# A change to a kernel

A Trainium2 kernel in raw Bass. Each change is traced through the code before it is run; then its result is given, and at the end why.

## The inputs

From the reference program:

~~~python
D_MODEL = 1024
BATCH = 1
SEQ = 256
DEPTH = 2
HEAD_DIM = 64
ROT_DIM = HEAD_DIM // 4
ROPE_THETA = 500000.0
EPS = 1e-6
Q_BLOCK = 128
A_HEADS = 4
IDX_HEADS = 8
IDX_DIM = 64
INDEX_TOPK = 256
B_HEADS = 4
MOBA_BLOCK = 256
MOBA_TOPK = 3
MOBA_Q_CHUNK = 16
C_HEADS = 4
C_VDIM = 2 * HEAD_DIM
D_FF = 2816
WIDTH_A = A_HEADS * HEAD_DIM
WIDTH_B = B_HEADS * HEAD_DIM
WIDTH_C = C_HEADS * C_VDIM
MIX_WIDTH = WIDTH_A + WIDTH_B + WIDTH_C
IN_SPLITS = (A_HEADS * HEAD_DIM, HEAD_DIM, HEAD_DIM, IDX_HEADS * IDX_DIM, IDX_DIM, IDX_HEADS,
             B_HEADS * HEAD_DIM, B_HEADS * HEAD_DIM, B_HEADS * HEAD_DIM,
             C_HEADS * 2 * HEAD_DIM, C_HEADS * 2 * HEAD_DIM, C_HEADS * C_VDIM,
             D_MODEL, D_MODEL, D_MODEL)
IN_WIDTH = sum(IN_SPLITS)
GDN_HEADS = 8
GDN_DK = 128
GDN_DV = 128
GDN_CONV = 4
CHUNK = 64
CNV_CH = 1024
CNV_K = 31
W_Q = GDN_HEADS * GDN_DK
W_K = GDN_HEADS * GDN_DK
W_V = GDN_HEADS * GDN_DV
W_Z = GDN_HEADS * GDN_DV
W_BETA = GDN_HEADS
def setup_inputs(seed=0):
    out = dict(first_inputs(seed))
    for name, value in second_inputs(seed + 1).items():
        if name != "x":
            out[name + "_2"] = value
    return out
def setup_inputs(seed=0):
    import zlib
    import numpy as np
    out = dict(_drawn_inputs(seed))
    spreads = {}
    factors = {'ffn1_norm_pre_2': 3.247,
     'ffn1_norm_post_2': 4.784,
     'mix_norm_post_2': 3.25,
     'gdn_norm_w_2': 11.846,
     'cnv_pw1_b_2': 4.087,
     'cnv_ln_g_2': 9.733,
     'cnv_ln_b_2': 4.214,
     'ffn2_norm_pre_2': 4.865,
     'ffn2_norm_post_2': 20.233,
     'cnv_b_o_2': 7.399}
    for name, (base, spread) in spreads.items():
        noise = np.random.default_rng([zlib.crc32(name.encode()), seed]).standard_normal(out[name].shape)
        drawn = base * np.exp(spread * noise) if base else spread * noise
        out[name] = __import__('jax').numpy.asarray(drawn.astype(out[name].dtype))
    for name, factor in factors.items():
        out[name] = (out[name] * factor).astype(out[name].dtype)
    return out
~~~

## The kernel

This version passes the check below. Parts that the changes do not touch are left out, as marked.

~~~python
import itertools
import math
from contextlib import ExitStack
import numpy as np
import concourse.bass as bass
from concourse import mybir
F32 = mybir.dt.float32
F32R = mybir.dt.float32r
I32 = mybir.dt.int32
ALU = mybir.AluOpType
ACT = mybir.ActivationFunctionType
AX = mybir.AxisListType
P = 128
D = 1024
KB = D // P
S = 256
QT = S // P
LAYERS = 2
WIDE = 14852
DFF = 2816
FB = DFF // P
# ... lines 22 to 27 left out
SLOTS = 4
SLOT = 1024
AHEAD = SLOTS - 1
# ... lines 31 to 43 stand in the diff
BEHIND = ("M6", "M2")
BLOCK = 4 * 512
FFN_LOADED = [not any(at <= i < at + PAIR_SLOTS for at in PAIR_AT) for i in range(FFN_TILES)]
# ... lines 47 to 60 left out
T1 = 2 * FFN_TILES + 4 * 7 + 2 * 12 + 16
T2 = 2 * FFN_TILES + 2 * 32 + 24
LOADED = []
for mixer in (T1 - 2 * FFN_TILES, T2 - 2 * FFN_TILES):
    LOADED += LAYERS * (FFN_LOADED + [True] * mixer + FFN_LOADED)
TILE_OF_LOAD = [i for i, loaded in enumerate(LOADED) if loaded]
# ... lines 67 to 73 left out
BANK_OF = {"VC": 0, "SA": 2, "QI": 0, "VB": 2, "BB": 0, "QC": 2, "KC": 0}
# ... lines 75 to 88 left out
    def __init__(self, sem, plan, name, env, once=False):
        self.sem, self.names, self.env, self.count, self.once = sem, [], env, 0, once
        self.plan = plan.setdefault(name, [])
    def did(self, event):
        if event not in self.names:
            self.names.append(event)
        assert not self.plan or self.plan[self.count % len(self.plan)] == event, event
        self.count += 1
        return 1
    def at(self, event, lay=None):
        if event not in self.plan:
            self.env.missing.append((self, event))
            return 1
        lay = 0 if self.once else self.env.lay if lay is None else lay
        return lay * len(self.plan) + self.plan.index(event) + 1
class Tiles:
# ... lines 105 to 110 left out
    def turn(self, i=0):
        return self.number(i) // SLOTS + 1
# ... lines 113 to 122 left out
def program(nc, a, out, plan):
    env = Env()
    counted = bool(plan)
    env.lay, env.missing = 0, []
    tracks = {}
    with ExitStack() as ctx:
# ... lines 129 to 143 left out
        sq = sb("sq", [KB, S])
        rstd = sb("rstd", [2, 2 * S])
        act2 = sb("act2", [2, QT, CHUNK])
        post = sb("post", [D])
# ... lines 148 to 168 left out
        W = sb("W", [WIDE])
# ... lines 170 to 199 left out
        first = {n: [track(f"first_{n}_{e}") for e in ("products", "scalar", "vector", "pool")] for n in names}
        first["ffn"] = [track(f"first_ffn_{e}") for e in ("products", "scalar", "vector")]
        second = {n: [track(f"second_{n}_{e}") for e in ("products", "scalar", "vector", "pool")] for n in
                  ("norm", "mix", "delta", "conv")}
        second["ffn"] = [track(f"second_ffn_{e}") for e in ("products", "scalar", "vector")]
        blocks_in = {n: sem(f"weight_block_loaded_{n}") for n in ("b11", "b12", "b21", "b22")}
# ... lines 206 to 209 left out
        def bank(b, at=0, to=512):
            return PS[:, b, at:to]
# ... lines 212 to 244 left out
        low_of = {n: lows[:, i * BLOCK:(i + 1) * BLOCK] for i, n in enumerate(raw)}
        raw["t3"], low_of["t3"] = raw["b12"], low_of["b12"]
        raw["t4"], low_of["t4"] = sq.rearrange("p k s -> p (k s)"), low_t4
        off[0] += 4 * S
# ... lines 249 to 255 stand in the diff
            def ld(dst, src):
                q.dma_start(dst, src, allow_slow_non_contiguous=dst.shape[0] == 8).then_inc(signal, 16)
# ... lines 258 to 291 left out
        def load_parts(sp, t, parts):
            if t.load() >= SLOTS:
                before = TILE_OF_LOAD[t.load() - SLOTS]
# ... lines 295 to 305 left out
            return w2d.rearrange("(k p) n -> p k n", p=P)
# ... lines 307 to 313 stand in the diff
            dst = raw[name].rearrange("p (k n) -> p k n", k=4)
            sp.dma_start(dst[:, :, 0:CHUNK], gate[:, ks, c:c + CHUNK]).then_inc(blocks_in[name], 16)
            sp.dma_start(dst[:, :, CHUNK:2 * CHUNK], up[:, ks, c:c + CHUNK]).then_inc(blocks_in[name], 16)
        def load_ffn(sp, t, ff, tag, lay, gate, up, down, mixer, before, between):
            def tile(c, kp):
                dst = slot(t.load_slot()).rearrange("p (k n) -> p k n", k=2)
# ... lines 320 to 354 stand in the diff
        def load_ba(sp, lay):
# ... lines 356 to 372 left out
        def _(sp):
            load_x(sp, 0)
            before = None
            for lay in range(LAYERS):
                t = Tiles(lay * T1)
                for half in range(2):
# ... lines 379 to 385 left out
                    def between(last=lay == LAYERS - 1 and half == 1):
                        if last:
                            load_params2(sp)
# ... lines 389 to 395 stand in the diff
                for half in range(2):
                    if half == 1:
                        w = kmajor(a["mix_w_in_2"][lay])
                        for n_, (name, c, n) in enumerate(MIX2_TILES):
# ... lines 400 to 405 left out
                    w = kmajor(a[f"ffn{half + 1}_w_in_2"][lay])
                    def between(lay=lay, half=half):
                        load_post(sp, stage2(lay, 2 * half), lay, f"ffn{half + 1}_norm_post_2")
                        if half == 0:
# ... lines 410 to 416 stand in the diff
                q, h = b // 2, slice(b % 2 * HALF, b % 2 * HALF + HALF)
# ... lines 418 to 465 left out
        half = [slice(b * HD, (b + 1) * HD) for b in range(2)]
# ... lines 467 to 477 left out
        def three(o, w, x, start, stop):
            first_ = mm(o, w[0], x[0], start=start, stop=False, skip_group_check=True)
            mm(o, w[0], x[1], start=False, stop=False, skip_group_check=True)
            return first_, mm(o, w[1], x[0], start=False, stop=stop, skip_group_check=True)
        def wblk(s, i, lo=0, hi=P):
            return wh[:, s, i * P + lo:i * P + hi], wl[:, s, i * P + lo:i * P + hi]
        def xblk(k, lo=0, hi=S):
            return xh[:, k, lo:hi], xl[:, k, lo:hi]
# ... lines 486 to 488 left out
        def high(e, t, n=1):
            for _ in range(n):
                e.wait_ge(landed[t.load_slot()], t.landed())
                e.wait_ge(used, t.number() + 1)
                dst, src = part_views(t, wh)
                act_(dst, src, ACT.Copy).then_inc(hi_ready, 1)
                t.k += 1
        def low(e, t, n=1, engine=None):
            for _ in range(n):
                e.wait_ge(hi_ready, t.number() + 1)
                dst, src = part_views(t, wl)
                (engine or v_).tensor_tensor(dst, src, part_views(t, wh)[0], ALU.subtract).then_inc(lo[t.slot()], 1)
                t.k += 1
        def low_ready(pe, t, i=0):
            pe.wait_ge(lo[t.slot(i)], t.turn(i) + 1)
# ... lines 504 to 520 left out
        def low_sum(e, t, n, half=None):
# ... lines 522 to 556 left out
        v_ = nc.vector
        def pe_down(pe, t, b0, tiles, rhs, ready, sig, middle=None, halves=False):
            tr, name = sig
            def part(i, c, ms, frees):
                for n, m in enumerate(ms):
                    one, ins = three(acc(m, b0), wblk(t.slot(i), m), rhs(c), c == 0 and m % 2 == 0, c == tiles - 1)
                    if n == 0 and frees:
                        one.then_inc(used, 1)
# ... lines 565 to 589 left out
        def pe_down_tok(pe, t, tiles, lhs, ready, sig, by_half=False, between=lambda: None, inner=lambda: None,
                        before=lambda c: None):
            tr, name = sig
            def part(i, c, q, frees, hs=(0, 1)):
                s_ = t.slot(i)
                for h in hs:
                    w = [z[:, s_, h * HALF:(h + 1) * HALF] for z in (wh, wl)]
                    one, ins = three(bank(2 * q + h), lhs(c, q), w, c == 0, c == tiles - 1)
                    if h == hs[0] and frees:
                        one.then_inc(used, 1)
# ... lines 600 to 646 left out
        def pe_sum_product(pe, t, ff, tag, p, n, part, start):
# ... lines 648 to 651 left out
            for k in range(4):
                at = slice(k % 2 * HALF, (k % 2 + 1) * HALF)
                lows_ = wp[:, k // 2, t.slot(u + 1), at] if n in BEHIND else low_of[RAW_OF[n]][:, k * HALF:(k + 1) * HALF]
                one, ins = three(bank(SUM_BANKS[n]), part(k), (wp[:, k // 2, t.slot(u), at], lows_), start and k == 0, k == 3)
                if k == 0:
                    one.then_inc(used, 2 if n in ("M3", "M4") else 1)
            ins.then_inc(ff[0].sem, ff[0].did(f"{tag}.{n}.{p}"))
        def pe_ffn(pe, t, ff, s, tag, first_at, by_half=False, between=lambda: None, down_at=None, inner=lambda: None):
            def turn(c):
                for q in range(QT):
                    pe.wait_ge(ff[2].sem, ff[2].at(f"{tag}.h{c}.{q}"))
                if c:
                    pe.wait_ge(ff[2].sem, ff[2].at(f"{tag}.hl{TURN_ORDER[TURN_ORDER.index(c) - 1]}"))
                for j in range(2):
                    for q in range(QT):
                        o = j * S + q * P
                        ins = nc.tensor.transpose(bank(4, o, o + P), act2[:, c % 2, q, j * P:(j + 1) * P], ident[:])
                ins.then_inc(ff[0].sem, ff[0].did(f"{tag}.ht{c}"))
            def gate_up(c, kp, q, i, frees):
                for kk in range(2):
                    k = 2 * kp + kk
# ... lines 673 to 698 stand in the diff
                return lambda k: (sums_h[i][:, k, q * P:(q + 1) * P], sums_l[i][:, k, q * P:(q + 1) * P])
            def two_chunks(p):
                product = lambda n, part, start=False: pe_sum_product(pe, t, ff, tag, p, n, part, start)
                product("M1", x_part(0, 0), True)
# ... lines 703 to 710 stand in the diff
                product("M3", sum_part(1, 0))
                pe.wait_ge(ff[1].sem, ff[1].at(f"{tag}.u2s.{p}"))
                product("M7", sum_part(0, 1))
                product("M2", x_part(4, 0), True)
                pe.wait_ge(ff[2].sem, ff[2].at(f"{tag}.c22.{p}"))
                product("M4", x_part(4, 1))
                t.k += PAIR_SLOTS
            for q in range(QT):
                for kp in range(4):
                    if q == 0:
                        low_ready(pe, t, kp)
                    gate_up(0, kp, q, kp, (kp == 0) if q == 0 else (kp > 0))
# ... lines 723 to 745 stand in the diff
                    down_at(c)
            pe_down_tok(pe, t, FB, hblk, ready, (ff[0], tag + ".dn"), by_half, between, inner, before)
        def pe_mix1(pe, t, tr, so, s, lay):
            def values(name, n, q, m, i, frees):
                for kk in range(2):
# ... lines 751 to 754 left out
                    one, ins = three(bank(BANK_OF[name] + q, 0, n), xblk(k, q * P, (q + 1) * P), w, k == 0, k == KB - 1)
                    if kk == 0 and frees:
                        one.then_inc(used, 1)
                return ins
            g = [0]
            def gate(between=lambda: None):
                k = g[0]
                g[0] += 1
                if k >= 2:
                    pe.wait_ge(so[1].sem, so[1].at(f"gate{k - 2}"))
                else:
                    pe.wait_ge(tr[2].sem, tr[2].at("y.QC"))
                for m in range(2):
                    low_ready(pe, t)
                    for j in range(2):
                        for k2 in range(4):
                            one, ins = three(bank(2 + k % 2, j * S, (j + 1) * S), wblk(t.slot(), 2 * k2 + j), xblk(4 * m + k2),
                                             (m, j, k2) == (0, 0, 0), (m, k2) == (1, 3))
                            if j == 0 and k2 == 0:
                                one.then_inc(used, 1)
# ... lines 775 to 777 left out
                ins.then_inc(so[0].sem, so[0].did(f"gate{k}"))
            def turn(name):
                c = TURNED.index(name)
                if name != "QI":
                    pe.wait_ge(tr[2].sem, tr[2].at("y." + name))
                if name in ("SA", "QI"):
                    pe.wait_ge(tr[1].sem, tr[1].at("cp.KI" if name == "SA" else "cp.QI"))
                if c:
                    pe.wait_ge(tr[1].sem, tr[1].at("hd." + TURNED[c - 1]))
                for i in range(4):
                    for q in range(QT):
                        o = i % 2 * S + q * P
                        ins = nc.tensor.transpose(bank(4 + i // 2, o, o + P), ybuf[:, c % 2, q, i * P:(i + 1) * P], ident[:])
                ins.then_inc(tr[0].sem, tr[0].did("t." + name))
# ... lines 792 to 804 left out
            def after(name, m):
                if (name, m) == ("QI", 2):
                    turn("SA")
                elif (name, m) == ("VB", 2):
                    turn("QI")
                elif (name, m) == ("BB", 0):
                    index(0)
                elif (name, m) == ("QC", 0):
                    index(2)
                elif (name, m) == ("QC", 2):
                    turn("BB")
                elif (name, m) == ("KC", 0):
                    index(4)
                elif (name, m) == ("KC", 2):
                    turn("QC")
# ... lines 820 to 983 left out
            def sums(j):
                n = j // 2
                pe.wait_ge(m2[1].sem, m2[1].at(f"l2sq{n}"))
                if j == 4:
                    pe.wait_ge(m2[1].sem, m2[1].at("btok"))
                else:
                    pe.wait_ge(m2[2].sem, m2[2].at(f"l2n{j - 1}"))
                mm(bank(4), ones, sqp(2 * (n % 2) + j % 2), start=True, stop=True).then_inc(
                    m2[0].sem, m2[0].did(f"l2s{j}"))
# ... lines 993 to 1023 left out
        def pe_delta(pe, t):
# ... lines 1025 to 1039 left out
            def turn(l, c, src):
                for h in range(4):
                    for r in half:
                        ins = mm(PS[r, 3 + 2 * c, h * HD:(h + 1) * HD], src[c][r, h, :], ident[r, r], start=True, stop=True)
                did(ins, f"{g}.tr{l}.{c}")
            for g in range(2):
# ... lines 1046 to 1085 left out
                pe.wait_ge(m2[1].sem, m2[1].at(f"silu{4 + g}"))
# ... lines 1087 to 1119 left out
                lo_, up = half
# ... lines 1121 to 1158 left out
            pe.wait_ge(cv[2].sem, cv[2].at("sq.all"))
# ... lines 1160 to 1167 left out
        def pe_setup(pe):
# ... lines 1169 to 1177 left out
            pe.wait_ge(params_in, N_PARAM)
            nc.tensor.transpose(bank(3, 0, SMALL), srow[0:SMALL, :], ident[0:SMALL, 0:SMALL]).then_inc(
# ... lines 1180 to 1186 stand in the diff
                        ins = nc.tensor.transpose(bank(6 + b, k * ROWS2, (k + 1) * ROWS2),
                                                  rows[0:ROWS2, (4 * b + k) * P:(4 * b + k + 1) * P],
                                                  ident[0:ROWS2, 0:ROWS2])
                    if b == 0:
# ... lines 1191 to 1197 stand in the diff
            pe.sem_inc(used, AHEAD)
            pe_setup(pe)
# ... lines 1200 to 1221 left out
        def act_rstd(e, tr, tag, src, scale, eps, n, i=0, ready=None, name=None):
# ... lines 1223 to 1232 left out
        def act_xh(e, s, q, ks, gain):
            for k in ks:
                e.wait_ge(xt_done, 8 * s + 4 * q + k // 2 + 1)
                act_(xh[:, k, q * P:(q + 1) * P], xt_bank(s, q, k), ACT.Identity, scale=gain(k)).then_inc(xh_made, 1)
        def act_sum(e, tr, name, col, src, spare, scale):
            act_(spare, src, ACT.Square, scale=scale, accum_out=ss[:, col:col + 1]).then_inc(tr[1].sem, tr[1].did(name))
        def act_root(e, tr, lay, made, tag, col, n=1, bias=None):
# ... lines 1240 to 1248 left out
        def act_post(e, tr, lay, tag, q, made, scale=1.0):
# ... lines 1250 to 1269 left out
        def act_mix_in(e, t, tr, s, gain, post=None):
# ... lines 1271 to 1285 left out
            else:
# ... lines 1287 to 1290 left out
                act_xh(e, s, 0, range(4, KB), gain)
                high(e, t, 1)
                stats(1)
                e.wait_ge(tr[1].sem, tr[1].at("mix.1.rstd"))
# ... lines 1295 to 1301 stand in the diff
                act_xh(e, s, 0, range(4), gain)
                high(e, t, 1)
                act_xh(e, s, 0, range(4, KB), gain)
# ... lines 1305 to 1330 left out
            def silu(c):
                for q in range(QT):
# ... lines 1333 to 1339 stand in the diff
                act_(act2[:, c % 2, q, :], src, ACT.Silu, scale=rs[:, q:q + 1]).then_inc(ff[1].sem, ff[1].did(f"{tag}.g{c}.{q}"))
            def turned(c):
                e.wait_ge(ff[0].sem, ff[0].at(f"{tag}.ht{c}"))
                act_(hh[:, 2 * c * S:(2 * c + 2) * S], bank(4), ACT.Copy).then_inc(
                    ff[1].sem, ff[1].did(f"{tag}.hh{c}"))
# ... lines 1345 to 1347 left out
            def sums_high():
                e.wait_ge(ff[2].sem, ff[2].at(f"{tag}.S4"))
                for i in range(2):
# ... lines 1351 to 1362 stand in the diff
                hi(p, "M2")
                hi(p, "M4")
                t.k += PAIR_SLOTS
# ... lines 1366 to 1375 left out
                silu_of(c, 1, bank(6, 0, CHUNK))
                high(e, t, 1)
# ... lines 1378 to 1417 stand in the diff
                return PS[:, BANK_OF[name]:BANK_OF[name] + 2, :]
            def square(name):
                n = NORMED[name]
                act_(sqh(TURNED.index(name) % 2, n), made(name)[:, :, 0:n], ACT.Square).then_inc(
                    tr[1].sem, tr[1].did("sq." + name))
# ... lines 1423 to 1486 left out
            def gate(parts=2):
# ... lines 1488 to 1490 left out
                e.wait_ge(so[0].sem, so[0].at(f"gate{k}"))
                act_(hidb(2 * k, 2), bank(2 + k % 2), ACT.Tanh, scale=0.5).then_inc(so[1].sem, so[1].did(f"gate{k}"))
# ... lines 1493 to 1552 left out
        def act_mix2(e, t):
            def silu(n):
                e.wait_ge(m2[2].sem, m2[2].at(f"q.{n}.{CTAPS - 1}.3"))
                z = heads[:, 4 * n:4 * n + 4, :]
                act_(z, z, ACT.Silu).then_inc(m2[1].sem, m2[1].did(f"silu{n}"))
# ... lines 1558 to 1566 left out
            def gated(num):
                e.wait_ge(m2[0].sem, m2[0].at(f"p.GLU_G{num}"))
                for b in range(4):
                    if num and b == 0:
                        e.wait_ge(m2[2].sem, m2[2].at(f"glu.{num - 1}.3"))
                    act_(gth[:, b, :], bank(2 + b // 2, b % 2 * S, (b % 2 + 1) * S), ACT.Tanh, scale=0.5,
                         bias=env.g2[:, 4 * num + b, B_G:B_G + 1]).then_inc(m2[1].sem, m2[1].did(f"gth.{num}.{b}"))
# ... lines 1574 to 1614 left out
        def act_delta(e, t, last_silu):
# ... lines 1616 to 1650 left out
            for g in range(2):
# ... lines 1652 to 1665 left out
                def blocks(b, n):
                    return bank(b, 0, 4 * n).rearrange("p (h n) -> p h n", h=4)
                for l in range(1, 6):
                    for c in range(QT):
                        wp(f"{g}.m{l}.{c}")
                        act_(m1n[c], blocks(2 + 2 * c, 32), ACT.Copy).then_inc(dl[1].sem, dl[1].did(f"{g}.mc{l}.{c}"))
                        if l > 1:
                            wp(f"{g}.tr{l - 1}.{c}")
                            act_(Uc[c], blocks(3 + 2 * c, HD), ACT.Copy).then_inc(dl[1].sem, dl[1].did(f"{g}.U{l - 1}.{c}"))
# ... lines 1675 to 1678 left out
                for c in range(QT):
                    wp(f"{g}.m6.{c}")
                    act_(m1[c][half[1]], blocks(2 + 2 * c, HD)[half[1]], ACT.Copy).then_inc(
# ... lines 1682 to 1703 left out
                if g == 1:
                    for k in range(4):
                        e.wait_ge(cv[2].sem, cv[2].at(f"cent{k}"))
                        act_(lnsq[k], blk2(conv, k), ACT.Square).then_inc(cv[1].sem, cv[1].did(f"ln.sq{k}"))
# ... lines 1708 to 1756 left out
            for k in range(KB):
                bo = env.g2[:, k, B_O:B_O + 1]
                act_(sq[:, k, :], hidb(KB + k), ACT.Identity, scale=bo, bias=bo).then_inc(m2[1].sem, m2[1].did(f"bo{k}"))
# ... lines 1760 to 1768 left out
        def _(e):
# ... lines 1770 to 1786 left out
            def cols2_made():
# ... lines 1788 to 1793 left out
            for lay in range(LAYERS):
# ... lines 1795 to 1799 left out
                act_ffn(e, t, first["ffn"], tr, s, "f0", lambda k: g1[:, k, 0:1], None, decays if lay == 0 else lambda: None,
                        1, angles if lay == 0 else lambda c: None)
# ... lines 1802 to 1808 stand in the diff
            for lay in range(LAYERS):
# ... lines 1810 to 1815 left out
                def post_of(tag, track_, made, scale=1.0, by_half=False, lay=lay):
                    at = lambda b: (track_.sem, track_.at(f"{made}.{b}", lay))
# ... lines 1818 to 1824 left out
                act_ffn(e, t, ff, tr, s + 2, "f1", lambda k: g2[:, k, G_F2:G_F2 + 1], post_of("pmix", mx[0], "out", 0.5),
                        more=0 if lay == LAYERS - 1 else 1)
                post = post_of("pf1", ff[0], "f1.dn")
# ... lines 1828 to 1837 left out
        def dve_xl(e, s, q, ks, gain):
            for k in ks:
                at = slice(q * P, (q + 1) * P)
                e.wait_ge(xh_made, part_of(s, q, k // 2 * 2 + 1))
                v_.scalar_tensor_tensor(xl[:, k, at], xt_bank(s, q, k), gain(k), xh[:, k, at], ALU.mult, ALU.subtract).then_inc(
                    xl_made, 1)
        def dve_parts(e, tr, dst, src, highs, made, name, blocks=range(4)):
            for b in blocks:
                e.wait_ge(tr[1].sem, tr[1].at(f"{made}{b}"))
                v_.tensor_tensor(blk2(dst, b), blk2(src, b), blk2(highs, b), ALU.subtract).then_inc(
                    tr[2].sem, tr[2].did(f"{name}{b}"))
        def low_merged(e, tr, b):
            e.wait_ge(tr[1].sem, tr[1].at(f"mh{b}"))
            v_.tensor_tensor(blk2(xl, b), bank(4 + b), blk2(xh, b), ALU.subtract).then_inc(tr[2].sem, tr[2].did(f"ml{b}"))
        def dve_post(e, tr, tag, loaded, lay, by_half=False):
            def gained(q):
                if q == 0:
                    e.wait_ge(post_in, loaded)
                for b in (2 * q, 2 * q + 1):
                    e.wait_ge(tr[1].sem, tr[1].at(f"{tag}.ss1.{b % 2}" if by_half and q else f"{tag}.ss{q}", lay))
                    v_.tensor_tensor(bank(b), bank(b), post[:, b % 2 * HALF:(b % 2 + 1) * HALF], ALU.mult).then_inc(
# ... lines 1859 to 1866 left out
        def dve_residual(e, track_, made, lay):
            def added(q):
                for b in (2 * q, 2 * q + 1):
                    e.wait_ge(track_.sem, track_.at(f"{made}.{b}", lay))
# ... lines 1871 to 1892 left out
        def dve_ffn(e, t, ff, tr, s, tag, gain, update=None, midway=lambda: None, chunk=lambda c: None):
# ... lines 1894 to 1917 left out
            dve_xl(e, s, 1, range(KB), gain)
# ... lines 1919 to 1925 stand in the diff
                v_.scalar_tensor_tensor(g_, src, rs[:, q:q + 1], g_, ALU.mult, ALU.mult).then_inc(
                    ff[2].sem, ff[2].did(f"{tag}.h{c}.{q}"))
            def turned(c):
                e.wait_ge(ff[1].sem, ff[1].at(f"{tag}.hh{c}"))
                at = slice(2 * c * S, (2 * c + 2) * S)
                v_.tensor_tensor(hl[:, at], bank(4), hh[:, at], ALU.subtract).then_inc(
                    ff[2].sem, ff[2].did(f"{tag}.hl{c}"))
# ... lines 1933 to 1958 stand in the diff
            def block1(p):
                e.wait_ge(blocks_in["b11"], blocks_landed(s, p))
                e.wait_ge(blocks_in["b12"], blocks_landed(s, p))
                block(p, "t1", "b12", "b11")
            def block2(p):
                e.wait_ge(blocks_in["b22"], blocks_landed(s, p))
                own(f"T1.{p}")
                block(p, "t2", "b22", "t1")
            def block3(p):
                own(f"T2.{p}")
                block(p, "t3", "b22", "b12")
            def block4(p):
                e.wait_ge(blocks_in["b21"], blocks_landed(s, p))
                if p == 0:
                    own("sl1")
                else:
                    e.wait_ge(ff[0].sem, ff[0].at(f"{tag}.M4.{p - 1}"))
                block(p, "t4", "b21", "t2")
            def low_whole(p, n, unread):
                own(f"{unread}.{p}")
                low_sum(e, t, n).then_inc(lo[t.slot(SUM_OF[n])], 1)
            def low_behind(n, half):
                low_sum(e, t, n, half).then_inc(lo[t.slot(SUM_OF[n] + half)], 1)
            def summed(p, dst, a_, b_, product, copy, name):
# ... lines 1983 to 1995 stand in the diff
                low_behind("M2", 1)
                summed(p, bank(7), bank(7), u2s, "M3", "u2s", "c12")
                low_whole(p, "M4", "T4")
                summed(p, m5s, bank(6), m5s, "M7", "m5s", "c22")
# ... lines 2000 to 2007 left out
                gated_of(c, 0, bank(5, CHUNK, 2 * CHUNK))
                low(e, t, 1)
                gated_of(c, 1, bank(6, CHUNK, 2 * CHUNK))
# ... lines 2011 to 2064 stand in the diff
            e.wait_ge(tr[1].sem, tr[1].at(f"relu{j}"))
            for i, h in enumerate(hs):
# ... lines 2067 to 2089 left out
        def dve_mix1(e, tr, so, lay):
            def squares(name):
                n, c = NORMED[name], TURNED.index(name) % 2
                e.wait_ge(tr[1].sem, tr[1].at("sq." + name))
# ... lines 2094 to 2117 left out
            def sines(name):
                if name == "QI":
                    e.wait_ge(tr[0].sem, tr[0].at("p.QI"))
                else:
                    e.wait_ge(tr[1].sem, tr[1].at("cp.WI" if name == "SA" else "sq." + name))
# ... lines 2123 to 2205 left out
            def gate(n, h0, b0, b):
# ... lines 2207 to 2245 left out
                step(e, pr, v_.tensor_scalar(red, red, magic, None, ALU.subtract), "turns")
# ... lines 2247 to 2309 left out
            def gated(num):
                e.wait_ge(m2[1].sem, m2[1].at(f"gth.{num}.3"))
                step(e, m2, v_.tensor_scalar(gth, gth, 1.0, 0.5, ALU.add, ALU.mult), f"sg{num}")
                e.wait_ge(m2[0].sem, m2[0].at(f"p.GLU_A{num}"))
                for b in range(4):
                    did(v_.scalar_tensor_tensor(glu[:, 4 * num + b, TAPS - 1:], bank(b // 2, b % 2 * S, (b % 2 + 1) * S),
                                                env.g2[:, 4 * num + b, B_A:B_A + 1], gth[:, b, :], ALU.add,
                                                ALU.mult), f"glu.{num}.{b}")
# ... lines 2318 to 2645 left out
~~~

## The check

Each version is built for the chip and then run in the instruction-level simulator with its race detector on. The run must end, and the outputs must be finite and agree with the reference within bounds. A version can fail by a data race, a semaphore race, a deadlock, NaN or inf, wrong values, a read of memory that it has not written, or a refusal by the build. The simulator fills memory that was never written with NaN and refuses most reads of bytes that still belong to an earlier tile.

## Change 1, to the kernel above

~~~diff
--- before.py
+++ after.py
@@ -31,13 +31,14 @@
 CHUNK = 256
 CHUNKS = DFF // CHUNK
 HALF = 512
-GU_BANKS = {0: (0, 2), 1: (6, 7), 2: (1, 3), 5: (0, 1), 6: (2, 3)}
-PAIRS = ((3, 4), (7, 8), (9, 10))
-PAIR_AT = (12, 29, 46)
+GU_BANKS = ((0, 2), (6, 7), (1, 3))
+PLAIN = 7
+PAIRS = ((7, 8), (9, 10))
 PAIR_SLOTS = 9
-DOWN_FRONT = 8
-FFN_TILES = 4 * 5 + 3 * PAIR_SLOTS + FB
-TURN_ORDER = (0, 1, 2, 4, 3, 5, 6, 8, 7, 10, 9)
+FRONT = 14
+PAIR_AT = (4 * PLAIN, 4 * PLAIN + PAIR_SLOTS + FRONT)
+FFN_TILES = 4 * PLAIN + len(PAIRS) * PAIR_SLOTS + FB
+TURN_ORDER = (0, 1, 2, 3, 4, 5, 6, 8, 7, 10, 9)
 SUM_OF = {"M1": 0, "M5": 1, "M6": 2, "M3": 4, "M7": 5, "M2": 6, "M4": 8}
 SUM_BANKS = {"M1": 6, "M6": 6, "M7": 6, "M4": 6, "M5": 7, "M3": 7, "M2": 5}
 RAW_OF = {"M1": "b11", "M5": "t1", "M6": "t2", "M3": "b22", "M7": "t3", "M2": "b21", "M4": "t4"}
@@ -249,7 +250,7 @@
         m5s = view(512)
         m1s, u2s = (rstd[:, 0, :], rstd[:, 1, :])
         held = lambda z: z.rearrange("p (k s) -> p k s", k=4)
-        tail = slice(2 * PAIRS[2][0] * S, FB * S)
+        tail = slice(2 * PAIRS[1][0] * S, FB * S)
         sums_h = (held(hh[:, tail]), held(sums_first))
         sums_l = (held(hl[:, tail]), held(sums_behind))
         def loader(q, signal):
@@ -307,7 +308,7 @@
         def ffn_number(s):
             return 2 * (s // 3) + s % 3 // 2
         def blocks_landed(s, p):
-            return 32 * (3 * ffn_number(s) + p + 1)
+            return 32 * (len(PAIRS) * ffn_number(s) + p + 1)
         def load_block(sp, p, name, gate, up):
             ks = slice(4 * (name[1] == "2"), 4 * (name[1] == "2") + 4)
             c = PAIRS[p][name[2] == "2"] * CHUNK
@@ -320,35 +321,30 @@
                 cols = slice(c * CHUNK, (c + 1) * CHUNK)
                 load_parts(sp, t, [(dst[:, :, 0:CHUNK], gate[:, 2 * kp:2 * kp + 2, cols]),
                                    (dst[:, :, CHUNK:2 * CHUNK], up[:, 2 * kp:2 * kp + 2, cols])])
-            def pair_blocks(p, after=lambda i: None):
-                for i, (name, product) in enumerate((("b11", "M1"), ("b12", "M7"), ("b22", "M3"), ("b21", "M2"))):
-                    track_, tag_, lay_, p_ = before or (None,) * 4 if p == 0 else (ff, tag, lay, p - 1)
-                    if track_:
-                        sp.wait_ge(track_[0].sem, track_[0].at(f"{tag_}.{product}.{p_}", lay_))
-                        if name == "b21":
-                            sp.wait_ge(track_[2].sem, track_[2].at(f"{tag_}.T4.{p_}", lay_))
-                    load_block(sp, p, name, gate, up)
-                    after(i)
-            for c in range(2):
+            def pair_block(p, name, product):
+                track_, tag_, lay_, p_ = before or (None,) * 4 if p == 0 else (ff, tag, lay, p - 1)
+                if track_:
+                    sp.wait_ge(track_[0].sem, track_[0].at(f"{tag_}.{product}.{p_}", lay_))
+                    if name == "b21":
+                        sp.wait_ge(track_[2].sem, track_[2].at(f"{tag_}.T4.{p_}", lay_))
+                load_block(sp, p, name, gate, up)
+            blocks = (("b11", "M1"), ("b12", "M7"), ("b22", "M3"), ("b21", "M2"))
+            for c in range(PLAIN):
+                if c == 2 and mixer:
+                    sp.wait_ge(mixer[0][2].sem, mixer[0][2].at("ml3", mixer[1]))
                 for kp in range(4):
+                    if c == 2:
+                        pair_block(0, *blocks[kp])
                     tile(c, kp)
-            if mixer:
-                sp.wait_ge(mixer[0][2].sem, mixer[0][2].at("ml3", mixer[1]))
-            pair_blocks(0, lambda i: tile(2, i))
-            t.k += PAIR_SLOTS
-            between()
-            for kp in range(4):
-                tile(5, kp)
-            pair_blocks(1)
-            for kp in range(4):
-                tile(6, kp)
+                if c == 2:
+                    between()
             t.k += PAIR_SLOTS
             for c in range(FB):
-                if c == DOWN_FRONT // 2:
-                    pair_blocks(2)
-                if c == DOWN_FRONT:
+                if c == FRONT:
                     t.k += PAIR_SLOTS
                 load_tile(sp, t, down[c * P:(c + 1) * P, :])
+                if c in range(1, 5):
+                    pair_block(1, *blocks[c - 1])
         def load_post(sp, s, lay, key):
             sp.wait_ge(x_upd, 4 * s + 4)
             sp.dma_start(post, a[key][lay].unsqueeze(0).to_broadcast([P, D])).then_inc(post_in, 16)
@@ -389,7 +385,7 @@
                     load_ffn(sp, t, first["ffn"], f"f{half}", lay, kmajor(a["ffn_w_gate"][lay, half]),
                              kmajor(a["ffn_w_up"][lay, half]), a["ffn_w_down"][lay, half],
                              (first["mix"], lay) if half == 1 else None, before, between)
-                    before = (first["ffn"], f"f{half}", lay, 2)
+                    before = (first["ffn"], f"f{half}", lay, 1)
                 assert t.k == T1
             for lay in range(LAYERS):
                 t = Tiles(lay * T2 + LAYERS * T1)
@@ -410,7 +406,7 @@
                             load_ba(sp, lay)
                     load_ffn(sp, t, second["ffn"], f"f{half}", lay, w[:, :, 0:DFF], w[:, :, DFF:2 * DFF],
                              a[f"ffn{half + 1}_w_out_2"][lay], (second["mix"], lay) if half == 1 else None, before, between)
-                    before = (second["ffn"], f"f{half}", lay, 2)
+                    before = (second["ffn"], f"f{half}", lay, 1)
                 assert t.k == T2
             ov = out.rearrange("a (t p) d -> p (a t) d", p=P)
             for b in range(4):
@@ -673,26 +669,26 @@
                     if c == 0:
                         pe.wait_ge(xl_made, 16 * s + 8 * q + k + 1)
                     w = [z[:, t.slot(i), kk * HALF:(kk + 1) * HALF] for z in (wh, wl)]
-                    one, ins = three(bank(GU_BANKS[c][q]), xblk(k, q * P, (q + 1) * P), w, k == 0, k == KB - 1)
+                    one, ins = three(bank(GU_BANKS[c % 3][q]), xblk(k, q * P, (q + 1) * P), w, k == 0, k == KB - 1)
                     if kk == 0 and frees:
                         one.then_inc(used, 1)
                     if k == KB - 1:
                         ins.then_inc(ff[0].sem, ff[0].did(f"{tag}.gu{c}.{q}"))
-            def plain(c, turns):
+            def plain(c):
                 for kp in range(4):
                     low_ready(pe, t)
                     for kk in range(2):
                         k = 2 * kp + kk
                         w = [z[:, t.slot(), kk * HALF:(kk + 1) * HALF] for z in (wh, wl)]
                         for q in range(QT):
-                            one, ins = three(bank(GU_BANKS[c][q]), xblk(k, q * P, (q + 1) * P), w, k == 0, k == KB - 1)
+                            one, ins = three(bank(GU_BANKS[c % 3][q]), xblk(k, q * P, (q + 1) * P), w, k == 0, k == KB - 1)
                             if kk == 0 and q == 0:
                                 one.then_inc(used, 1)
                             if k == KB - 1:
                                 ins.then_inc(ff[0].sem, ff[0].did(f"{tag}.gu{c}.{q}"))
                     t.k += 1
-                    if kp < len(turns):
-                        turn(turns[kp])
+                    if kp == 1:
+                        turn(c - 1)
             def x_part(k0, q):
                 return lambda k: xblk(k0 + k, q * P, (q + 1) * P)
             def sum_part(i, q):
@@ -703,8 +699,8 @@
                 if p == 0:
                     pe.wait_ge(ff[2].sem, ff[2].at(f"{tag}.sl1"))
                 product("M5", sum_part(1, 1), True)
-                if p < 2:
-                    turn(PAIRS[p][0] - 1)
+                if p == 0:
+                    turn(PLAIN - 1)
                 pe.wait_ge(ff[1].sem, ff[1].at(f"{tag}.m1s.{p}"))
                 product("M6", sum_part(0, 0))
                 pe.wait_ge(ff[1].sem, ff[1].at(f"{tag}.m5s.{p}"))
@@ -723,23 +719,21 @@
                     if q == 0 and kp == first_at:
                         pe_xt_ffn(pe, s, 1)
             t.k += 4
-            plain(1, (0,))
-            plain(2, (1,))
+            for c in range(1, PLAIN):
+                plain(c)
             two_chunks(0)
-            plain(5, (4, 3))
-            plain(6, (5,))
-            two_chunks(1)
             def hblk(c, q):
                 at = slice(c * S + q * P, c * S + (q + 1) * P)
                 return hh[:, at], hl[:, at]
             def before(c):
-                if c == DOWN_FRONT:
-                    two_chunks(2)
+                if c == FRONT:
+                    two_chunks(1)
             def ready(c):
-                if c in (1, 2):
-                    turn(PAIRS[1][2 - c])
-                if c in (DOWN_FRONT + 1, DOWN_FRONT + 2):
-                    turn(PAIRS[2][DOWN_FRONT + 2 - c])
+                for at, (one, other) in zip((0, FRONT), PAIRS):
+                    if c == at + 1:
+                        turn(other)
+                    elif c == at + 2:
+                        turn(one)
                 if c % 2 == 0:
                     pe.wait_ge(ff[2].sem, ff[2].at(f"{tag}.hl{c // 2}"))
                 if down_at is not None:
@@ -1180,7 +1174,7 @@
                 pro_pe.sem, pro_pe.did("small"))
             pe_idle(ones, 4, P)
         def pe_setup2(pe, c):
-            if c == 10:
+            if c == 6:
                 pe.wait_ge(params2_in, N_PARAM2)
                 for b in range(2):
                     for k in range(4):
@@ -1191,7 +1185,7 @@
                         ins = nc.tensor.transpose(bank(6, 4 * ROWS2, 4 * ROWS2 + LAYERS), srow[0:LAYERS, :],
                                                   ident[0:LAYERS, 0:LAYERS])
                     ins.then_inc(pro_pe.sem, pro_pe.did(f"cols2.{b}"))
-            elif c == 16:
+            elif c == FRONT - 1:
                 pe.wait_ge(pro_act.sem, pro_act.at("cols2.1"))
         @block.tensor
         def _(pe):
@@ -1295,7 +1289,8 @@
                 for b in (2, 3):
                     act_(tok(sqt, b), tok(x, b), ACT.Copy, scale=rs[:, 1:2]).then_inc(xn_made, 1)
             act_xh(e, s, 1, range(KB), gain)
-        def act_ffn(e, t, ff, tr, s, tag, gain, post=None, midway=lambda: None, more=1, chunk=lambda c: None):
+        def act_ffn(e, t, ff, tr, s, tag, gain, post=None, midway=lambda: None, more=1, chunk=lambda c: None,
+                    middle=lambda: None):
             if s == 0:
                 high(e, t, 1)
                 load_x(e, 1)
@@ -1333,7 +1328,7 @@
                     e.wait_ge(ff[0].sem, ff[0].at(f"{tag}.gu{c}.{q}"))
                     if c == 0:
                         e.wait_ge(tr[1].sem, tr[1].at(f"{tag}.rstd"))
-                    silu_of(c, q, bank(GU_BANKS[c][q], 0, CHUNK))
+                    silu_of(c, q, bank(GU_BANKS[c % 3][q], 0, CHUNK))
             def silu_of(c, q, src):
                 if c >= 2:
                     e.wait_ge(ff[0].sem, ff[0].at(f"{tag}.ht{c - 2}"))
@@ -1351,12 +1346,12 @@
                     act_(sums_h[i], sq[:, 4 * i:4 * i + 4, :], ACT.Copy).then_inc(ff[1].sem, ff[1].did(f"{tag}.sh{i}"))
             hi = lambda p, n: high_sum(e, t, ff, s, tag, p, n)
             def two_chunks(p, c, d):
-                if p < 2:
+                if p == 0:
                     silu(c - 1)
                 kept(m1s, "M1", "m1s", p)
                 hi(p, "M3")
                 kept(m5s, "M5", "m5s", p)
-                if p < 2:
+                if p == 0:
                     turned(c - 1)
                 hi(p, "M7")
                 kept(u2s, "M6", "u2s", p)
@@ -1378,40 +1373,38 @@
                 turned(d)
                 high(e, t, 1)
                 turned(c)
-            def sums_front(p):
-                hi(p, "M1")
-                hi(p, "M5")
-                hi(p, "M6")
             silu(0)
             high(e, t, 3)
             turned(0)
             chunk(1)
+            high(e, t, 2)
+            for c in range(2, PLAIN - 1):
+                silu(c - 1)
+                high(e, t, 2)
+                turned(c - 1)
+                chunk(c)
+                if c == 4:
+                    sums_high()
+                high(e, t, 2)
+            silu(PLAIN - 2)
             high(e, t, 1)
-            sums_high()
-            high(e, t, 1)
-            silu(1)
-            high(e, t, 1)
-            turned(1)
-            chunk(2)
-            sums_front(0)
+            hi(0, "M1")
+            turned(PLAIN - 2)
+            hi(0, "M5")
+            hi(0, "M6")
             two_chunks(0, *PAIRS[0])
-            high(e, t, 2)
-            silu(5)
-            high(e, t, 1)
-            turned(5)
-            for c in range(3, 7):
+            for c in range(PLAIN - 1, CHUNKS + 1):
                 chunk(c)
-            sums_front(1)
+            high(e, t, 4)
+            middle()
+            high(e, t, FRONT - 5 - 4)
+            hi(1, "M1")
+            hi(1, "M5")
+            hi(1, "M6")
             two_chunks(1, *PAIRS[1])
-            high(e, t, DOWN_FRONT - 5)
-            for c in range(7, CHUNKS + 1):
-                chunk(c)
-            sums_front(2)
-            two_chunks(2, *PAIRS[2])
             tables(LN_EXP)
-            high(e, t, 4)
             midway()
-            high(e, t, FB - DOWN_FRONT - 5 - 4 + more)
+            high(e, t, FB - FRONT - 5 + more)
         def act_mix1(e, t, tr, so):
             def made(name):
                 e.wait_ge(tr[0].sem, tr[0].at("p." + name))
@@ -1802,7 +1795,7 @@
                 act_mix_in(e, t, tr, s + 1, lambda k: g1[:, k, 1:2])
                 act_mix1(e, t, first["mix"], first["soft"])
                 act_ffn(e, t, first["ffn"], tr, s + 2, "f1", lambda k: g1[:, k, 2:3], None,
-                        cols2_made if lay == LAYERS - 1 else lambda: None)
+                        middle=cols2_made if lay == LAYERS - 1 else lambda: None)
                 assert t.k == T1 + 1
             e.wait_ge(pro_act.sem, pro_act.at("cols2.1"))
             post = None
@@ -1919,7 +1912,7 @@
             low(e, t, 2)
             def gated(c):
                 for q in range(QT):
-                    gated_of(c, q, bank(GU_BANKS[c][q], CHUNK, 2 * CHUNK))
+                    gated_of(c, q, bank(GU_BANKS[c % 3][q], CHUNK, 2 * CHUNK))
             def gated_of(c, q, src):
                 e.wait_ge(ff[1].sem, ff[1].at(f"{tag}.g{c}.{q}"))
                 g_ = act2[:, c % 2, q, :]
@@ -1933,26 +1926,29 @@
             def own(name):
                 e.wait_ge(ff[2].sem, ff[2].at(f"{tag}.{name}"))
             q0, q1, front, back = slice(0, P), slice(P, S), slice(0, 4), slice(4, KB)
-            def sums():
+            def sums0():
                 e.wait_ge(tr[1].sem, tr[1].at(f"{tag}.ss1"))
                 v_.tensor_tensor(sq, xh, xl, ALU.add).then_inc(ff[2].sem, ff[2].did(f"{tag}.S0"))
+            def sums1():
                 own("S0")
                 v_.tensor_tensor(sq[:, back, q1], sq[:, front, q1], sq[:, back, q1], ALU.add).then_inc(
                     ff[2].sem, ff[2].did(f"{tag}.S1"))
+            def sums3():
                 own("S1")
                 v_.tensor_tensor(sq[:, front, q1], sq[:, front, q0], sq[:, front, q1], ALU.subtract).then_inc(
                     ff[2].sem, ff[2].did(f"{tag}.S3"))
+            def sums2():
                 own("S3")
                 v_.tensor_tensor(sq[:, front, q0], sq[:, back, q1], sq[:, front, q0], ALU.subtract).then_inc(
                     ff[2].sem, ff[2].did(f"{tag}.S2"))
+            def sums4():
                 own("S2")
                 v_.tensor_tensor(sq[:, back, q0], sq[:, back, q0], sq[:, front, q0], ALU.subtract).then_inc(
                     ff[2].sem, ff[2].did(f"{tag}.S4"))
-            def sums_low():
-                for i in range(2):
-                    e.wait_ge(ff[1].sem, ff[1].at(f"{tag}.sh{i}"))
-                    v_.tensor_tensor(sums_l[i], sq[:, 4 * i:4 * i + 4, :], sums_h[i], ALU.subtract).then_inc(
-                        ff[2].sem, ff[2].did(f"{tag}.sl{i}"))
+            def sums_low(i):
+                e.wait_ge(ff[1].sem, ff[1].at(f"{tag}.sh{i}"))
+                v_.tensor_tensor(sums_l[i], sq[:, 4 * i:4 * i + 4, :], sums_h[i], ALU.subtract).then_inc(
+                    ff[2].sem, ff[2].did(f"{tag}.sl{i}"))
             def block(p, n, a_, b_):
                 v_.tensor_tensor(raw[n], raw[a_], raw[b_], ALU.subtract).then_inc(
                     ff[2].sem, ff[2].did(f"{tag}.{n.upper()}.{p}"))
@@ -1983,13 +1979,13 @@
                 e.wait_ge(ff[0].sem, ff[0].at(f"{tag}.{product}.{p}"))
                 e.wait_ge(ff[1].sem, ff[1].at(f"{tag}.{copy}.{p}"))
                 v_.tensor_tensor(dst, a_, b_, ALU.add).then_inc(ff[2].sem, ff[2].did(f"{tag}.{name}.{p}"))
-            def two_chunks(p, c, d, between=lambda: None):
+            def two_chunks(p, c, d):
                 low_behind("M6", 0)
                 low_behind("M6", 1)
-                if p < 2:
+                if p == 0:
                     gated(c - 1)
                 low_whole(p, "M3", "T3")
-                if p < 2:
+                if p == 0:
                     turned(c - 1)
                 low_whole(p, "M7", "T3")
                 low_behind("M2", 0)
@@ -2011,54 +2007,42 @@
                 low(e, t, 1)
                 turned(d)
                 low(e, t, 1)
-                between()
                 turned(c)
-            gated(0)
-            low(e, t, 3)
-            turned(0)
-            sums()
+            beside = {1: (sums0, lambda: None), 2: (sums1, sums3), 3: (sums2, sums4),
+                      4: (lambda: sums_low(0), lambda: sums_low(1)), 5: (lambda: block1(0), lambda: block2(0))}
+            for c in range(1, PLAIN - 1):
+                gated(c - 1)
+                low(e, t, 3 if c == 1 else 2)
+                turned(c - 1)
+                beside[c][0]()
+                chunk(c)
+                low(e, t, 1)
+                beside[c][1]()
+                low(e, t, 1)
+            gated(PLAIN - 2)
             low(e, t, 1)
-            sums_low()
-            low(e, t, 1)
-            chunk(1)
-            gated(1)
-            low(e, t, 1)
-            turned(1)
-            block1(0)
             low_whole(0, "M1", "T1")
-            block2(0)
+            turned(PLAIN - 2)
             low_whole(0, "M5", "T2")
             block3(0)
             block4(0)
-            chunk(2)
-            two_chunks(0, *PAIRS[0], lambda: block1(1))
+            two_chunks(0, *PAIRS[0])
+            for c in range(PLAIN - 1, CHUNKS + 1):
+                chunk(c)
+            low(e, t, 1)
+            block1(1)
             low(e, t, 2)
             block2(1)
+            low(e, t, 1)
             block3(1)
-            gated(5)
-            low(e, t, 1)
-            turned(5)
-            for c in range(3, 7):
-                chunk(c)
+            low(e, t, 2)
+            block4(1)
+            low(e, t, 3)
             low_whole(1, "M1", "T1")
             low_whole(1, "M5", "T2")
-            block4(1)
-            two_chunks(1, *PAIRS[1], lambda: block1(2))
-            for i in range(DOWN_FRONT - 5):
-                low(e, t, 1)
-                if i == 0:
-                    block2(2)
-                if i == 1:
-                    block3(2)
-            for c in range(7, CHUNKS + 1):
-                chunk(c)
-            low_whole(2, "M1", "T1")
-            low_whole(2, "M5", "T2")
-            block4(2)
-            two_chunks(2, *PAIRS[2])
-            low(e, t, 4)
+            two_chunks(1, *PAIRS[1])
             midway()
-            low(e, t, FB - DOWN_FRONT - 5 - 4)
+            low(e, t, FB - FRONT - 5)
         def dve_index(e, tr, j):
             q, hs = INDEX_HEADS[j]
             nk = P * (q + 1)
~~~

### Trace

1. Hunks in order.
 - Constants: PLAIN=7, two pairs (7,8) and (9,10), FRONT=14, `PAIR_AT`=(28,51), FFN_TILES=28+18+22=68. `GU_BANKS` becomes a tuple of three, indexed `c % 3`.
 - `tail` uses `PAIRS[1][0]`; `blocks_landed` uses `len(PAIRS)`.
 - `load_ffn`: block loads are interleaved with the tiles of c=2 and with down tiles 1 to 4; `before` names pair 1.
 - PE: `plain(c)` with `turn(c - 1)` after kp 1, then `two_chunks`, `before`, `ready`; `pe_setup2` moves to c=6 and c=13 (banks 6, 7).
 - ACT: new order of `high`, `silu`, `turned`, `sums_high`, `hi`; `cols2_made` becomes `middle`.
 - DVE: the sums are split over c=1 to 4 in `beside`, with `block1(0)` and `block2(0)` at c=5; blocks of pair 1 sit among the `low` calls.

2. Do the four tile counters agree? SP: 7*4=28, +9=37, down 0..13 gives 51, +9=60, 8 more gives 68. PE: `t.k += 4`, six `plain` calls give 28, pair, 14 down tiles, pair, 8. ACT: the old code made 3+1+1+1 after `silu(0)` to reach 12, so 6 precede it. Now 6+3+2=11, four trips of 4 give 27, one more 28. `two_chunks` makes 5 (the old `DOWN_FRONT - 5` shows it); 4+5 more make 14; after the second pair 5+3=8, plus `more`. DVE: 6+(3+1+1)=11, four trips of 4 give 27, +1=28; after the pair 5+1+2+1+2+3=14; then 5+3. All agree with `PAIR_AT`.

3. Slots. Bases: T1=204 and T2=224; the FFN bases 0, 136 (first) and 156 (second) are 0 mod 4. Pairs start at slots 0 and 3. At slot 3, M6 uses slots 1 and 2 and M2 the same; at slot 0 both use 2 and 3. Each of the nine entries raises `lo` once through `SUM_OF` and its `+ half`, so `turn()` still counts.

4. PSUM reuse: can gu3 (banks 0, 2) overwrite gu0 before it is read? `plain(2)` has begun only after `turn(0)`, which waits on `{tag}.h0.{q}`, the DVE's last read. gu4 (6, 7) follows `turn(1)`, gu5 (1, 3) follows `turn(2)`, gu6 (0, 2) follows `turn(3)`. M1 in bank 6 follows `turn(4)`. The down sums use banks 0 to 3: h5 and h6 are waited for by `turn(5)` in `plain(6)` and `turn(6)` in `two_chunks(0)`. Each reader is closed by a semaphore, as the Trainium skill's PSUM page demands bank by bank.

5. Bank 4 and turn order. PE calls 0..5, 6, then 8 at c=1, 7 at c=2, 10 at c=15, 9 at c=16. `TURN_ORDER` lists exactly that, so each waits for the previous `hl`. `ready` needs hl6 at c=12, hl7 at c=14, hl8 at c=16, hl9 at c=18, hl10 at c=20; every turn precedes its wait. `act2`: `silu_of` waits `ht{c - 2}`; for 9 and 10 these are ht7 and ht8, already issued.

6. Early chunks: can `plain(1)` lock up? `turn(0)` stands after tile 5. Six lows exist before `gated(0)`, and six highs before `silu(0)`. The ninth high needs `used` 9, which is AHEAD 3 plus six consumed tiles; these come before `turn(0)`. Middle trip c=3: `turn(2)` follows tile 13 and needs h2; DVE reaches `gated(2)` with 15 lows done. Last: `turn(5)` follows tile 25; DVE has 27 lows before `gated(5)`. No cycle.

7. Sums. ACT waits S4 at c=4 after 21 highs; DVE issues S4 in trip 3 between its 18th and 19th low, without needing more than 19 highs. DVE then waits sh0 in trip 4 before `chunk(4)`, while ACT runs `chunk(4)` before `sums_high()`. Would ACT's `chunk(4)` need DVE's `chunk(4)`? That would be a cycle. The bodies of the angle chunks are left out. In the old order ACT's `chunk(1)` likewise preceded `sums_high` and DVE's `chunk(1)` followed `sums_low`, which excludes such a wait for c=1; c=2 is excluded too, since DVE's `chunk(2)` stood after lows that needed ACT's later `hi`. For c=4 no printed line decides it, so it remains a risk.

8. Does anything overwrite `sq` between S0 and sl1? The chunks now run between them. Old `chunk(2)` on DVE ran while t4, which is `sq`, was live from `block4(0)` to `low_whole(0, "M4", "T4")`, so that chunk left it intact. `block4(0)` waits `own("sl1")`. The chains S0 to S4 keep their `own` waits.

9. Block loads. Pair 0 loads wait for products of pair 1 of the preceding FFN and for `ml3`. Pair 1: SP waits M1.0 after down 1, M7.0 after down 2, M3.0 after down 3, M2.0 and T4.0 after down 4. Could M2.0 need down 5? ACT's `hi(p, "M2")` and `hi(p, "M4")` precede `t.k += PAIR_SLOTS`; DVE's M2 lows also precede its down lows. PE issues M2 before any down product. No circle. `blocks_landed` counts 32 per pair and name, two pairs per FFN, matching the two 16-increments of `load_block`.

10. Pair 1 on DVE: `block1(1)` comes after low 6 of the down tiles and waits b11 and b12. SP needs M2.0 to pass b21 before down 5; that is met. `block4(1)` waits M4.0, then b21. The raw t1 and t2 of pair 0 were read by ACT's high and DVE's low before; PE's M5.0 and M6.0, which read `low_of` and `wp`, come before M7.0, for which SP waits ahead of b12. ACT's `hi(1, ...)` comes after 14 highs, and DVE makes T1.1 and T2.1 without waiting for those `hi`.

11. Tail alias: `PAIRS[1][0]` is 9, the same bytes as before. The sums there are read by the second pair's products; hh9 and hh10 are written only after ht9 and ht10, which PE issues behind those products, and matmuls complete in order by the TensorE page.

12. `cols2`: PE transposes into banks 6 and 7 at c=6, after `turn(8)` and `turn(7)` waited for the last readers. ACT calls `middle()` after nine down highs; tile 8 needs only six consumed, down 0 to 5, so PE reaches c=6. At c=13 PE waits `cols2.1` before M1 rewrites bank 6. DMA of the parameters is started by `between`, after tile 11 as before. ACT's writes in `cols2_made` now precede the second pair; its lines and the place of `g2` are left out.

13. Weighing: counts, banks, turn order, block reuse and hand-offs all close on printed lines. The riskiest new access is gu3 into banks 0 and 2, closed by `pe.wait_ge(ff[2].sem, ff[2].at(f"{tag}.h{c}.{q}"))` in `turn(0)`. What stays open is a deadlock at chunk 4 or an alias of `cols2_made`, neither shown by a printed line. The forecast is that this version passes.

Verdict before the run: it passes the check (chance of passing: 76 in 100).

### Result

The version passed the check. It also gave the right result on a Trainium2 chip.

## Why change 1 passed

A near version read memory that it had not written, or went out of bounds:

~~~text
RuntimeError: Attempt to read data for sbuf tensor W (id: 31) accessed memory that's potentially conflicting with
  - sum_lows (line 168, 
~~~

From that version to this one:

~~~diff
--- before.py
+++ after.py
@@ -2038,7 +2038,6 @@
             low(e, t, 2)
             block4(1)
-            low(e, t, 2)
+            low(e, t, 3)
             low_whole(1, "M1", "T1")
-            low(e, t, 1)
             low_whole(1, "M5", "T2")
             two_chunks(1, *PAIRS[1])
~~~

The version holds because the DVE tile counter stands at 51, the second entry of `PAIR_AT`, when `low_whole(1, "M1", "T1")` runs. The first pair ends at 28+9=37. `two_chunks(0, ...)` adds 5, and the calls around the block steps add 1+2+1+2+3=9, giving 51. `low(e, t, 3)` placed before that call keeps this right.

`low_whole` raises `lo[t.slot(SUM_OF[n])]`, so its slot follows the counter directly. The PE counts 14 front tiles before `two_chunks(1)`, and ACT makes 14 highs before `hi(1, "M1")`. The deciding rule comes from the code: all three engines must enter the pair at one tile number.

In the near version, `low(e, t, 2)` left the counter at 50. M1's increment then went to `lo` of slot 2, which belongs to the last front down tile, instead of slot 3. The following `low(e, t, 1)` brought the counter to 51, so M5 and the later operations stood at their right tile numbers again. Only M1 was misplaced, which left `lo` of slot 2 one ahead and that of slot 3 one behind.

The message reports a read of `W` that conflicts with `sum_lows`. Its printed part names no instruction, and `low_sum` and the memory layout are left out. The read is likely ACT's high of M1, which reads the raw block in `W` after the misplaced M1 low, no longer waiting for it, has written there.

The trace in hindsight. The forecast was right. Step 2 decided it: its DVE sum "5+1+2+1+2+3=14" recounts correctly, and 37+14=51 is the entry that the near version missed for M1. One detail of step 10 is false: `block4` waits first for `blocks_in["b21"]` and then for `M4.0`, not the other way round. It does no harm, because both waits stand before the subtraction.

The result settles two doubts for this check: step 7's possible cycle at `chunk(4)` and step 12's place of `cols2_made`. Both rested on left-out bodies. Step 8's argument about `sq` covered only `chunk(2)`, while chunks 1 to 4 now run between S0 and sl1, so the others were a guess. Step 13 named the reuse of banks 0 and 2 as riskiest; the near version failed at the counter instead.

To carry over. When tile steps are regrouped around operations addressed by a running tile counter, check the counter's value at each such operation on every engine, since a total that agrees at the end can hide one operation moved a slot early.
